# Adaptive-norm transformer block with attention, state-space and gated feed-forward branches

A Trainium2 kernel in Tile, and a series of changes to it. Each change is traced through the code, then its result is given.

Weights stream in through `entries`: `load_to` loads a raw block, and `process_to` either splits it into a high part `wh` and a low part `wl` or folds it into an adaptive-norm vector. `run_jobs` walks one job list; before each job it calls `flush`, processes entries two jobs ahead, traces the job's matmuls, and then calls `advance` so that generators interleave with later jobs. Accumulators live in the PSUM pools `psa` and `pss`, and their evacuations wait in `deferred` as posts. Tile derives every semaphore from the order in which accesses are traced, and pools hand out slots by tag. Attention scratch is different: `att_tile` rotates by hand over columns of the one tile `part`, so there the traced order alone protects the data.

## The inputs

The reference program's inputs, by name, type and shape:

~~~text
x: float32 [1, 256, 2048]
c: float32 [1, 2048]
w_ada: float32 [1, 2048, 12288]
b_ada: float32 [1, 12288]
norm1_g: float32 [1, 2048]
w_in: float32 [1, 2048, 15248]
cq_norm_g: float32 [1, 512]
ckv_norm_g: float32 [1, 256]
kidx_norm_g: float32 [1, 64]
kidx_norm_b: float32 [1, 64]
w_uq: float32 [1, 512, 2048]
w_iq: float32 [1, 512, 1024]
w_uk: float32 [1, 256, 2048]
w_uv: float32 [1, 256, 2048]
rel_bias: float32 [32, 16]
conv_w: float32 [1, 4, 6144]
conv_b: float32 [1, 6144]
dt_bias: float32 [1, 64]
a_log: float32 [1, 64]
d_skip: float32 [1, 64]
ssm_norm_g: float32 [1, 4096]
w_proj_a: float32 [1, 2048, 2048]
w_proj_b: float32 [1, 4096, 2048]
w_out: float32 [1, 2048, 2048]
norm2_g: float32 [1, 2048]
w_gate: float32 [1, 2048, 5632]
w_up: float32 [1, 2048, 5632]
w_down: float32 [1, 5632, 2048]
final_g: float32 [2048]
~~~

## The kernel

This version passes the check below. Parts that the changes do not touch are left out, as marked.

~~~python
from collections import deque
from contextlib import ExitStack
import concourse.bass as bass
import concourse.tile as tile
from concourse import mybir
from concourse._compat import with_exitstack
from concourse.masks import make_identity
F32 = mybir.dt.float32
F32R = mybir.dt.float32r
AF = mybir.ActivationFunctionType
ALU = mybir.AluOpType
PSUM = bass.MemoryType.PSUM
DRAM = bass.MemoryType.DRAM
P = 128
NACC = 4
NSA = 6
LEAD = 5
ORD = 1
AHEAD = 2
PAIRPS = 1
BG = (2, 6, 6, 24, 6)
ADAF = 8
DDP = 0
BGG = 1
EV0 = 1
EV1 = 0
SPOOL = 0
TILEW = True
PARTS = (4, 4, 4, 4)
NS = 40
L = 256
D = 2048
KT = D // P
NH = 16
FF = 5632
FT = FF // P
EPS = 1e-6
NEG = -1e30
LOW = -2e38
GONE = -3e38
C_C, C_N1, C_BADA, C_CQ, C_CKV, C_CW, C_CB, C_SSM, C_N2, C_FIN = 0, 16, 32, 128, 132, 134, 326, 374, 406, 422
NCOLS = 438
@with_exitstack
# ... lines 44 to 65 left out
):
    nc = tc.nc
    act, dve, pool, pe = nc.scalar, nc.vector, nc.gpsimd, nc.tensor
    def open_pool(stack, name, bufs=1, space=None):
        kw = {} if space is None else {"space": space}
        if TILEW and name in ("pa1", "pa2", "pb1", "pb2", "pc", "pf"):
            kw["reuse_waits"] = "tile"
        return stack.enter_context(tc.tile_pool(name=name, bufs=bufs, **kw))
# ... lines 74 to 83 left out
    def ps_side(name):
        return pss.tile([P, 512], F32, tag="ps", name=name)
# ... lines 86 to 91 left out
    def load_to(n):
        while state["loaded"] < min(n, len(entries)):
            e = state["loaded"]
            if e < LEAD:
                raw = part[:, 8 * e : 8 * e + 8].rearrange("p a b -> p (a b)")
            else:
                raw = wp.tile([P, 2048], F32, tag="raw", name=f"raw{e}")
            src = entries[e][0]
            nc.sync.dma_start(raw[:, : src.shape[1]], src)
            raws[e] = raw
            state["loaded"] += 1
    def process_to(n):
        while state["done"] <= n:
            e = state["done"]
            load_to(e + (8 if e < LEAD else 3))
            entries[e][1](raws.pop(e))
            state["done"] += 1
    def advance():
        for _ in range(len(gens)):
            g = gens.popleft()
            try:
                next(g)
                gens.append(g)
            except StopIteration:
                pass
        if serial:
            try:
                next(serial[0])
            except StopIteration:
                serial.popleft()
    def drain():
        while gens or serial:
            advance()
    class Job:
        def __init__(self, src, fn, pre=None, ticks=1, on_pool=False):
            self.on_pool = on_pool
            self.fn, self.pre, self.ticks = fn, pre, ticks
            self.entry = len(entries)
            entries.append((src, self.split))
        def split(self, raw):
            self.wh = wp.tile([P, 16, P], F32R, tag="wh", name=f"wh{self.entry}")
            self.wl = wp.tile([P, 16, P], F32R, tag="wl", name=f"wl{self.entry}")
            whf = self.wh.rearrange("p a b -> p (a b)")
            wlf = self.wl.rearrange("p a b -> p (a b)")
            act.activation(whf, raw, AF.Copy)
            eng = pool if self.on_pool else dve
            eng.tensor_tensor(wlf, raw, whf.bitcast(F32), op=ALU.subtract)
    jobs = []
    def flush():
        while deferred:
            deferred.popleft()[1]()
    def run_jobs():
        for i, job in enumerate(jobs):
            if ORD:
                flush()
            if ORD == 2:
                for _ in range(job.ticks):
                    advance()
            process_to(jobs[min(i + AHEAD, len(jobs) - 1)].entry)
            if job.pre:
                job.pre()
            state["job"] = i
            job.fn(job.wh, job.wl)
            while deferred and deferred[0][0] < i:
                deferred.popleft()[1]()
            if ORD < 2:
                for _ in range(job.ticks):
                    advance()
    def mm3(acc, wh, wl, rhs, first, last):
        pe.matmul(acc, wh, rhs, start=first, stop=last)
        pe.matmul(acc[:, :L], wl, rhs[:, :L], start=False, stop=last, skip_group_check=True)
    accs = {}
    def product_jobs(key, srcs, order, rhs, post, pre=None, ticks=1, pref=None):
# ... lines 165 to 167 left out
        def body(part):
            def fn(wh, wl):
                for t, (m, k) in enumerate(part):
                    n = seen.get(m, 0)
                    if n == 0:
                        if pref:
                            pref(m)
                        while deferred and len(deferred) + len(accs) >= NACC:
                            deferred.popleft()[1]()
                        accs[key, m] = psa.tile([P, 512], F32, tag="acc", name=f"acc_{key}_{m}")
                    acc = accs[key, m]
                    mm3(acc, wh[:, t], wl[:, t], rhs(k), n == 0, n == count[m] - 1)
                    seen[m] = n + 1
                    if n == count[m] - 1:
                        del accs[key, m]
                        deferred.append((state["job"], lambda m=m, acc=acc: post(m, acc)))
            return fn
        for g, src in enumerate(srcs):
            jobs.append(Job(src, body(order[16 * g : 16 * g + 16]), pre if g == 0 else None, ticks))
    def evac(acc, dst):
        lo = tmp.tile([P, L], F32, tag="ev", name="ev", bufs=3)
        act.activation(lo, acc[:, L:], AF.Copy)
        dve.tensor_tensor(dst, acc[:, :L], lo, op=ALU.add)
    def split_act(val, hl):
        act.activation(hl[:, :L], val, AF.Copy)
        dve.tensor_tensor(hl[:, L:], val, hl[:, :L].bitcast(F32), op=ALU.subtract)
    cc = cst.tile([P, NCOLS], F32, name="cc")
    nc.sync.dma_start(cc, cols)
    rw = mxp.tile([P, L], F32, name="rw")
    nc.sync.dma_start(rw, rows.partition_broadcast(P))
    dsk = mxp.tile([P, 32], F32, name="dsk")
# ... lines 199 to 201 left out
    ident = cst.tile([P, P], F32, name="ident")
    make_identity(nc, ident)
    ones = cst.tile([P, P], F32, name="ones")
    pool.memset(ones, 1.0)
    tri = mxp.tile([P, P], F32, name="tri")
    pool.affine_select(tri, ones, [[1, P]], ALU.is_ge, 0.0, base=0, channel_multiplier=-1)
    eps = cst.tile([P, 1], F32, name="eps")
    pool.memset(eps, EPS)
    cact = cst.tile([P, 16], F32, name="cact")
    a1 = cst.tile([P, 16], F32, name="a1")
    s1 = cst.tile([P, 16], F32, name="s1")
    mods = cst.tile([P, 4, 16], F32, name="mods")
    a2 = cst.tile([P, 16], F32, name="a2")
    dt = mxp.tile([P, 2, 64], F32, name="dt")
    acs = mxp.tile([P, 2, 64], F32, name="acs")
    dend = mxp.tile([P, 64], F32, name="dend")
    ctmp = cst.tile([P, 16], F32, name="ctmp")
# ... lines 219 to 222 left out
    d_z = dr.tile([32, P, L], F32, name="d_z")
    d_sa = dr.tile([16, P, L], F32, name="d_sa")
    d_x1 = dr.tile([16, P, L], F32, name="d_x1")
    d_sga = dr.tile([16, P, L], F32, name="d_sga")
    d_sgb = dr.tile([16, P, L], F32, name="d_sgb")
    d_acs = dr.tile([64, L], F32, name="d_acs")
    d_rb = dr.tile([16, 384], F32, name="d_rb")
    d_tz = dr.tile([16, P, 384], F32, name="d_tz")
    def inv_rms(dst, ps, n):
        act.activation(dst, ps, AF.Sqrt, bias=eps[: dst.shape[0]], scale=1.0 / n)
        dve.reciprocal(dst, dst)
    def rms_rows(sums, n, name):
        ps = ps_side(name)
        for c in range(2):
            for i, s in enumerate(sums):
                pe.matmul(
                    ps[:, c : c + 1], s[:, c * P : c * P + P], ones[:, 0:1], start=(i == 0), stop=(i == len(sums) - 1)
                )
        r = tmp.tile([P, 2], F32, tag="rcol", name="rcol")
        inv_rms(r, ps[:, 0:2], n)
        ps = ps_side(name + "b")
        for c in range(2):
            pe.matmul(
                ps[:, c * P : c * P + P], r[:, c : c + 1].to_broadcast([P, P]), ident, start=True, stop=True
            )
        return ps[:, :L]
    h = hp.tile([P, KT, 512], F32R, tag="h", name="h")
    A = {}
    sta, sts, st0 = ExitStack(), ExitStack(), ExitStack()
    pa = open_pool(sta, "pa")
    A["kv"] = pa.tile([P, 2, 512], F32R, name="kvs")
    A["cq"] = pa.tile([P, 4, 512], F32R, name="cqs")
    A["sc"] = pa.tile([P, 384], F32, name="sc")
    pS = open_pool(sts, "ps_part")
    part = pS.tile([P, NS, L], F32, name="part")
    p0 = open_pool(st0, "p0")
    xs0 = p0.tile([P, KT, L], F32, name="xs0")
    for q in range(4):
        nc.sync.dma_start(xs0[:, 4 * q : 4 * q + 4], x[4 * q : 4 * q + 4].rearrange("k p t -> p k t"))
    def norm1():
        sqa = p0.tile([P, L], F32, name="sqa")
        r0 = p0.tile([P, L], F32, name="r0")
        for k in range(KT):
            sq = p0.tile([P, L], F32, tag="sq", name="sq", bufs=2) if k else sqa
            act.activation(sq, xs0[:, k], AF.Square)
            if k:
                pool.tensor_tensor(sqa, sqa, sq, op=ALU.add)
        act.activation(r0, rms_rows([sqa], D, "n1"), AF.Copy)
        return r0
    r0 = norm1()
    def ada1_entries(k0, n):
        w = 256 * n
        per = 2048 // w
        off = 16 * P * 256 * k0
        res = []
        def fn_for(a, b):
            def fn(raw):
                if a == 0:
                    state["acc"] = p0.tile([P, 256 * max(PARTS)], F32, tag="aacc", name=f"aacc{k0}", bufs=2)
                acc = state["acc"][:, :w]
                for k in range(a, b):
                    r = raw[:, w * (k - a) : w * (k - a) + w]
                    if k == 0:
                        dve.tensor_scalar(acc, r, cact[:, 0:1], None, op0=ALU.mult)
                    else:
                        dve.scalar_tensor_tensor(acc, r, cact[:, k : k + 1], acc, op0=ALU.mult, op1=ALU.add)
                if b == KT:
                    finish(acc)
            return fn
        def finish(acc):
            ps = ps_side(f"ada{k0}")
            for b in range(2 * n):
                pe.matmul(ps[:, b : b + 1], acc[:, b * P : b * P + P], ones[:, 0:1], start=True, stop=True)
            sl = slice(k0, k0 + n)
            dve.tensor_tensor(s1[:, sl], ps[:, 0:n], cc[:, C_BADA + k0 : C_BADA + k0 + n], op=ALU.add)
            dve.tensor_tensor(a1[:, sl], ps[:, n : 2 * n], cc[:, C_BADA + 16 + k0 : C_BADA + 16 + k0 + n], op=ALU.add)
            dve.scalar_tensor_tensor(
                a1[:, sl], a1[:, sl], 1.0, cc[:, C_N1 + k0 : C_N1 + k0 + n], op0=ALU.add, op1=ALU.mult
            )
            for k in range(k0, k0 + n):
                val = p0.tile([P, L], F32, tag="hval", name="hval", bufs=2)
                dve.scalar_tensor_tensor(val, xs0[:, k], a1[:, k : k + 1], r0, op0=ALU.mult, op1=ALU.mult)
                act.activation(h[:, k, :L], val, AF.Identity, bias=s1[:, k : k + 1])
                dve.scalar_tensor_tensor(
                    h[:, k, L:], val, s1[:, k : k + 1], h[:, k, :L].bitcast(F32), op0=ALU.add, op1=ALU.subtract
                )
            if k0 + n == KT:
                st0.close()
                open_a1()
        for a in range(0, KT, per):
            b = min(a + per, KT)
            src = ada1[off + P * w * a : off + P * w * b].rearrange("(p f) -> p f", p=P)
            res.append((src, fn_for(a, b)))
        return res
    def ada2_entry(v, half, g):
        def fn(raw):
            if g == 0:
                state["acc2"] = bgp.tile([P, 1024], F32, tag="acc2", name=f"acc2_{v}_{half}")
            a = state["acc2"]
            for j in range(2):
                k = 2 * g + j
                r = raw[:, 1024 * j : 1024 * j + 1024]
                if k == 0:
                    dve.tensor_scalar(a, r, cact[:, 0:1], None, op0=ALU.mult)
                else:
                    dve.scalar_tensor_tensor(a, r, cact[:, k : k + 1], a, op0=ALU.mult, op1=ALU.add)
            if g == 7:
                ps = ps_side(f"ada2_{v}_{half}")
                for b in range(8):
                    pe.matmul(ps[:, b : b + 1], a[:, b * P : b * P + P], ones[:, 0:1], start=True, stop=True)
                o = C_BADA + 16 * (v + 2) + 8 * half
                s = slice(8 * half, 8 * half + 8)
                dve.tensor_tensor(mods[:, v, s], ps[:, 0:8], cc[:, o : o + 8], op=ALU.add)
                if v == 2:
                    o = C_N2 + 8 * half
                    dve.scalar_tensor_tensor(a2[:, s], mods[:, 2, s], 1.0, cc[:, o : o + 8], op0=ALU.add, op1=ALU.mult)
                if v in (0, 3):
                    dve.tensor_scalar(mods[:, v, s], mods[:, v, s], 0.5, None, op0=ALU.mult)
        entries.append((ada2[16 * v + 8 * half + g], fn))
    bg = deque()
    def add_bg(n=1):
        for _ in range(n):
            if bg:
                ada2_entry(*bg.popleft())
    hr = lambda k: h[:, k]
    def full(key, src, post, **kw):
        product_jobs(key, [src], [(0, k) for k in range(KT)], hr, lambda m, acc: post(acc), **kw)
# ... lines 350 to 354 left out
    def att_tile(tag):
        a, n = slots[tag]
        i = turn[tag] = turn.get(tag, -1) + 1
        a += n * (i % (4 if n == 384 else 2))
        return flatpart[:, a : a + n]
    def open_a1():
        p1 = A["t"] = open_pool(sta1, "pa1", 2)
        A["qi"] = p1.tile([P, 8, L], F32, name="qi", bufs=1)
        A["kT"] = p1.tile([P, L], F32, name="kT", bufs=1)
        A["wi"] = p1.tile([P, 2, 16], F32, name="wi", bufs=1)
        A["kd"], A["wi0"], A["lat"] = part[:, 0], part[:, 1], part[:, 2:8]
    def open_a2():
        drain()
        sta1.close()
        A["t"] = open_pool(sta2, "pa2", 2)
        A["o"] = A["t"].tile([P, 16, 512], F32R, name="o", bufs=1)
    def bias_gen():
        pa = A["t"]
        oh = pa.tile([32, 384], F32, tag="oh", name="oh", bufs=1)
        rb = pa.tile([32, 16], F32, tag="rb", name="rb", bufs=1)
# ... lines 375 to 379 left out
        rs = pa.tile([16, 384], F32, tag="rs", name="rs", bufs=1)
# ... lines 381 to 385 left out
    def kd_gen():
# ... lines 387 to 391 left out
        tk = t.tile([P, 4, P], F32, tag="tk", name="tk", bufs=1)
# ... lines 393 to 395 left out
        st = t.tile([P, 2, 6], F32, tag="st", name="st", bufs=1)
        mv = t.tile([P, 2, 2], F32, tag="mv", name="mv", bufs=1)
# ... lines 398 to 403 left out
        v = t.tile([P, 2, 64], F32, tag="spv", name="spv", bufs=1)
        e = t.tile([P, 2, 64], F32, tag="spe", name="spe", bufs=1)
        u = t.tile([P, 2, 64], F32, tag="spu", name="spu", bufs=1)
        w = t.tile([P, 2, 64], F32, tag="spw", name="spw", bufs=1)
# ... lines 408 to 426 left out
        na = t.tile([P, 64], F32, tag="na", name="na", bufs=1)
        act.activation(na, rw[:, 192:256], AF.Exp)
        yield
        da = t.tile([P, 2, 64], F32, tag="da", name="da", bufs=1)
# ... lines 431 to 440 left out
        at = t.tile([64, L], F32, tag="at", name="at", bufs=1)
# ... lines 442 to 446 left out
    def norm_gen():
        t = A["t"]
        lat = A["lat"]
        sq = t.tile([P, 6, L], F32, tag="lsq", name="lsq", bufs=1)
# ... lines 451 to 457 left out
        rr = t.tile([P, 2, L], F32, tag="lrr", name="lrr", bufs=1)
# ... lines 459 to 461 left out
        ri = t.tile([P, 2, 1], F32, tag="ri", name="ri", bufs=1)
# ... lines 463 to 473 left out
        kn = t.tile([P, 2, P], F32, tag="kn", name="kn", bufs=1)
# ... lines 475 to 486 left out
    def index_gen():
        t = A["t"]
        sc, kT, wi = A["sc"], A["kT"], A["wi"]
        for hd in range(NH):
# ... lines 491 to 495 left out
            rl = t.tile([P, 384], F32, tag="rl", name="rl")
# ... lines 497 to 509 left out
        for r in range(8):
            for b, s in ((0, slice(0, 128)), (1, slice(128, 384))):
                m8 = t.tile([P, 8], F32, tag=f"m8{b}", name="m8")
# ... lines 513 to 519 left out
    def add_part(r, k0, n):
        def post(m, acc):
            lo = tmp.tile([P, L], F32, tag="ev", name="ev", bufs=3)
            act.activation(lo, acc[:, L:], AF.Copy)
            v = part[:, m]
            if r == 0 and EV0:
                act.activation(v, acc[:, :L], AF.Copy)
                pool.tensor_tensor(v, v, lo, op=ALU.add)
                return
            if r == 0:
                dve.tensor_tensor(v, acc[:, :L], lo, op=ALU.add)
                return
            pool.tensor_tensor(v, v, lo, op=ALU.add)
            if EV1 and m % EV1 == 0:
                hi = tmp.tile([P, L], F32, tag="ev", name="evh", bufs=3)
                act.activation(hi, acc[:, :L], AF.Copy)
                pool.tensor_tensor(v, v, hi, op=ALU.add)
            else:
                dve.tensor_tensor(v, acc[:, :L], v, op=ALU.add)
            if r < len(PARTS) - 1:
                return
            if m == 1:
                gens.append(bias_gen())
                gens.append(kd_gen())
            elif m == 7:
                gens.append(norm_gen())
            elif m >= 8:
                act.activation(v, v, AF.Tanh, scale=0.5)
                if m % 4 == 3:
                    d, i = (d_sga, m - 11) if m < 24 else (d_sgb, m - 27)
                    nc.sync.dma_start(d[i : i + 4].rearrange("m p t -> p m t"), part[:, m - 3 : m + 1])
        return [(m, k) for m in range(NS) for k in range(k0, k0 + n)], post
    def add_parts():
# ... lines 553 to 562 left out
        def body(tiles):
            def fn(wh, wl):
                for t, (r, m, k, post, n) in enumerate(tiles):
                    c = seen.get((r, m), 0)
                    if c == 0:
                        while deferred and len(deferred) + len(accs) >= NSA:
                            deferred.popleft()[1]()
                        i = state["sacc"] = state.get("sacc", -1) + 1
                        if i % NSA < NACC:
                            accs[r, m] = psa.tile([P, 512], F32, tag="acc", name=f"acc_s{r}_{m}")
                        else:
                            accs[r, m] = pss.tile([P, 512], F32, tag="ps", name=f"acc_s{r}_{m}")
                    acc = accs[r, m]
                    mm3(acc, wh[:, t], wl[:, t], h[:, k], c == 0, c == n - 1)
                    seen[r, m] = c + 1
                    if c == n - 1:
                        del accs[r, m]
                        deferred.append((state["job"], lambda m=m, acc=acc, post=post: post(m, acc)))
            return fn
        entries.extend(adas[0])
        for g in range(len(flat) // 16):
            jobs.append(Job(w_s[g], body(flat[16 * g : 16 * g + 16]), on_pool=SPOOL and g % SPOOL == SPOOL - 1))
            for r in range(len(PARTS) - 1):
                a = starts[r] // 16
                b = a + ADAF
                if a <= g < b:
                    q = adas[r + 1]
                    entries.extend(q[len(q) * (g - a) // (b - a) : len(q) * (g - a + 1) // (b - a)])
    def add_iq():
        def post(m, acc):
            evac(acc, A["qi"][:, m])
        product_jobs(
            "iq", [w_iq[0], w_iq[1]], [(m, k) for m in range(8) for k in range(4)], lambda k: A["cq"][:, k], post
        )
    def add_z(j, ticks=1):
        def post(acc):
            z = tmp.tile([P, L], F32, tag="zv", name="zv")
            th = tmp.tile([P, L], F32, tag="zt", name="zt")
            evac(acc, z)
            act.activation(th, z, AF.Tanh, scale=0.5)
            dve.scalar_tensor_tensor(th, th, 1.0, z, op0=ALU.add, op1=ALU.mult)
            nc.sync.dma_start(d_z[j], th)
        full(f"z{j}", w_z[j], post, ticks=ticks)
    QS = 128.0 ** -0.5
    def head_gen(hd, q, k, v, t1):
        t = A["t"]
        o = A["o"][:, hd]
        i = hd % 2
        ps = ps_side(f"lg{hd}")
        pe.matmul(ps[:, 0:128], q[:, i, 0:128], k[:, i, 0:128], start=True, stop=True)
        pe.matmul(ps[:, 128:384], q[:, i, 128:256], k[:, i], start=True, stop=True)
        bm = att_tile("bm")
        sc = A["sc"]
        pool.tensor_tensor(bm[:, 0:128], t1[:, i, 128:256], sc[:, 0:128], op=ALU.add)
        pool.tensor_tensor(bm[:, 128:384], t1[:, i], sc[:, 128:384], op=ALU.add)
        yield
        lg = att_tile("lg")
        mx = t.tile([P, 4], F32, tag="mx", name="mx")
        for b, s in ((0, slice(0, 128)), (1, slice(128, 384))):
            dve.tensor_tensor_reduce(lg[:, s], ps[:, s], bm[:, s], 1.0, GONE, ALU.add, ALU.max, mx[:, b : b + 1])
        dve.tensor_scalar(mx[:, 0:2], mx[:, 0:2], -1.0, None, op0=ALU.mult)
        for b, s in ((0, slice(0, 128)), (1, slice(128, 384))):
            act.activation(lg[:, s], lg[:, s], AF.Exp, bias=mx[:, b : b + 1], accum_out=mx[:, 2 + b : 3 + b])
        yield
        dve.reciprocal(mx[:, 2:4], mx[:, 2:4])
        for b, s in ((0, slice(0, 128)), (1, slice(128, 384))):
            dve.tensor_scalar(lg[:, s], lg[:, s], mx[:, 2 + b : 3 + b], None, op0=ALU.mult)
        yield
        ps = ps_side(f"pT{hd}")
        for b in range(3):
            pe.transpose(ps[:, b * P : b * P + P], lg[:, b * P : b * P + P], ident)
        pT = att_tile("pT")
        act.activation(pT, ps[:, :384], AF.Copy)
        yield
        ps = ps_side(f"av{hd}")
        pe.matmul(ps[:, 0:128], v[:, 0, i * P : i * P + P], pT[:, 0:128], start=True, stop=True)
        pe.matmul(ps[:, 128:256], v[:, 0, i * P : i * P + P], pT[:, 128:256], start=True, stop=False)
        pe.matmul(ps[:, 128:256], v[:, 1, i * P : i * P + P], pT[:, 256:384], start=False, stop=True)
        yield
        split_act(ps[:, :L], o)
    def add_pair(j):
        def fn(wh, wl):
            flush()
            t = A["t"]
            kv, cq = A["kv"], A["cq"]
            q = att_tile("q").rearrange("p (a b) -> p a b", a=2)
            k = att_tile("k").rearrange("p (a b) -> p a b", a=2)
            v = att_tile("v").rearrange("p (a b) -> p a b", a=2)
            t1 = att_tile("t1").rearrange("p (a b) -> p a b", a=2)
            s = d_tz[2 * j : 2 * j + 2]
            nc.sync.dma_start(t1, bass.AP(s.tensor, s.offset + 127, [[383, P], [P * 384, 2], [1, L]]))
            for i in range(2):
                if i and PAIRPS:
                    acc = ps_side("acc_q")
                else:
                    acc = psa.tile([P, 512], F32, tag="acc", name="acc_q")
                for c in range(4):
                    mm3(acc, wh[:, 4 * i + c], wl[:, 4 * i + c], cq[:, c], c == 0, c == 3)
                lo = tmp.tile([P, L], F32, tag="ev", name="ev", bufs=3)
                act.activation(lo, acc[:, L:], AF.Copy, scale=QS)
                dve.scalar_tensor_tensor(q[:, i], acc[:, :L], QS, lo, op0=ALU.mult, op1=ALU.add)
            for i in range(2):
                if i and PAIRPS:
                    acc = ps_side("acc_k")
                else:
                    acc = psa.tile([P, 512], F32, tag="acc", name="acc_k")
                for c in range(2):
                    mm3(acc, wh[:, 8 + 2 * i + c], wl[:, 8 + 2 * i + c], kv[:, c], c == 0, c == 1)
                evac(acc, k[:, i])
            acc = psa.tile([P, 512], F32, tag="acc", name="acc_v")
            whv = wh.rearrange("p a b -> p (a b)")
            wlv = wl.rearrange("p a b -> p (a b)")
            for s in range(2):
                a = acc[:, s * L : s * L + L]
                for c in range(2):
                    vh = whv[:, 1536 + c * L : 1536 + c * L + L]
                    vl = wlv[:, 1536 + c * L : 1536 + c * L + L]
                    khi = kv[:, c, s * P : s * P + P]
                    klo = kv[:, c, L + s * P : L + s * P + P]
                    pe.matmul(a, khi, vh, start=(c == 0), stop=False)
                    pe.matmul(a, khi, vl, start=False, stop=False)
                    pe.matmul(a, klo, vh, start=False, stop=(c == 1))
            act.activation(v.rearrange("p a b -> p (a b)"), acc, AF.Copy)
            for i in range(2):
                gens.append(head_gen(2 * j + i, q, k, v, t1))
        jobs.append(Job(w_att[j], fn, ticks=2))
    def add_pa(m, pre=None):
        def post(_, acc):
            sa = tmp.tile([P, L], F32, tag="zt", name="sa")
            evac(acc, sa)
            dve.scalar_tensor_tensor(sa, A.pop(("sga", m)), 1.0, sa, op0=ALU.add, op1=ALU.mult)
            nc.sync.dma_start(d_sa[m], sa)
        def pref(_):
            sg = A["sga", m] = tmp.tile([P, L], F32, tag="zv", name="sgar")
            nc.sync.dma_start(sg, d_sga[m])
        product_jobs(f"pa{m}", [w_pa[m]], [(m, k) for k in range(KT)], lambda k: A["o"][:, k], post, pre=pre, pref=pref)
    stb = ExitStack()
    stb2 = ExitStack()
    B = {}
    def open_b():
        drain()
        flush()
        sta2.close()
        sts.close()
        sta.close()
        B["p"] = open_pool(stb, "pb1")
        B["pb"] = B["p"].tile([P, 16, L], F32, name="pbacc")
# ... lines 710 to 712 left out
        B["u"] = [t.tile([P, 3 + L], F32, name=f"u{i}") for i in range(2)]
        for u in B["u"]:
            pool.memset(u[:, 0:3], 0.0)
    def conv_post(g, i):
        j = 4 * g + i if i < 4 else (32 + g if i == 4 else 40 + g)
        def post(acc):
            t = B["t"]
            u = B["u"][i % 2]
            if i == 0:
                while len(serial) > 1:
                    advance()
                B["xc"] = t.tile([P, 4, L], F32, tag="xc", name="xc", bufs=2)
                B["bc"] = t.tile([P, 2, L], F32, tag="bc", name="bc", bufs=1)
                B["ar"] = t.tile([P, 8, L], F32, tag="ar", name="ar", bufs=1)
                nc.sync.dma_start(B["ar"], d_acs[8 * g : 8 * g + 8].partition_broadcast(P))
            evac(acc, u[:, 3:])
            c = t.tile([P, L], F32, tag="cv", name="cv", bufs=2)
            th = t.tile([P, L], F32, tag="ct", name="ct", bufs=1)
            w = lambda k: cc[:, C_CW + 48 * k + j : C_CW + 48 * k + j + 1]
            act.activation(c, u[:, 3:], AF.Identity, scale=w(3), bias=cc[:, C_CB + j : C_CB + j + 1])
            for k in range(3):
                dve.scalar_tensor_tensor(c, u[:, k : k + L], w(k), c, op0=ALU.mult, op1=ALU.add)
            act.activation(th, c, AF.Tanh)
            dst = B["xc"][:, i] if i < 4 else B["bc"][:, i - 4]
            dve.scalar_tensor_tensor(dst, th, 1.0, c, op0=ALU.add, op1=ALU.mult)
            if i == 5:
                serial.append(ssd_gen(g, B["xc"], B["bc"], B["ar"]))
        return post
    def ssd_gen(g, xc, bc, ar):
        t = B["t"]
        hs = slice(8 * g, 8 * g + 8)
        px = [ps_side("px0"), ps_side("px1")]
        for c in range(2):
            for j in range(4):
                pe.transpose(px[c][:, j * P : j * P + P], xc[:, j, c * P : c * P + P], ident)
        pcb = ps_side("pcb")
        for c in range(2):
            s = slice(c * P, c * P + P)
            pe.matmul(pcb[:, s], bc[:, 0, s], bc[:, 1, s], start=True, stop=True)
        pe.transpose(pcb[:, 256:384], bc[:, 0, 0:P], ident)
        cbm = t.tile([P, 2, P], F32, tag="cbm", name="cbm", bufs=1)
        bt = t.tile([P, P], F32, tag="bt", name="bt", bufs=1)
        xd = t.tile([P, 2, 512], F32, tag="xd", name="xd", bufs=1)
        cd = t.tile([P, 8, P], F32, tag="cd", name="cd", bufs=1)
        act.activation(cd, ar[:, :, 128:256], AF.Exp)
        yield
        dd = ar
        for i in range(8):
            for c in range(2):
                a = acs[:, c, 8 * g + i : 8 * g + i + 1]
                s = dd[:, i, c * P : c * P + P]
                (pool if c and DDP else dve).tensor_scalar(s, s, a, a, op0=ALU.min, op1=ALU.subtract)
        ddf = dd.rearrange("p a b -> p (a b)")
        act.activation(ddf, ddf, AF.Exp)
        yield
        for c in range(2):
            dve.tensor_tensor(
# ... lines 770 to 774 left out
        dve.tensor_tensor(cbm, pcb[:, :L].rearrange("p (c t) -> p c t", c=2), tri[:, None, :].to_broadcast([P, 2, P]), op=ALU.mult)
        act.activation(bt, pcb[:, 256:384], AF.Copy)
        xe = t.tile([P, 512], F32, tag="xe", name="xe", bufs=1)
        pool.tensor_tensor(
            xe.rearrange("p (h q) -> p h q", h=8),
            xd[:, 0].rearrange("p (h q) -> p h q", h=8),
# ... lines 781 to 784 left out
        for c in range(2):
            s = slice(c * P, c * P + P)
            dve.tensor_tensor(dd[:, :, s], dd[:, :, s], cbm[:, c][:, None, :].to_broadcast([P, 8, P]), op=ALU.mult)
        dve.tensor_tensor(cd, cd, bc[:, 1, 128:256][:, None, :].to_broadcast([P, 8, P]), op=ALU.mult)
        yield
        pst = ps_side("pst")
        pe.matmul(pst, bt, xe, start=True, stop=True)
        st = t.tile([P, 512], F32, tag="xe", name="sta", bufs=1)
        act.activation(st, pst, AF.Copy)
        yield
        sqa = t.tile([P, L], F32, tag="ysqa", name="ysqa", bufs=1)
        def load_z(j):
            z = t.tile([P, L], F32, tag="zr", name="zr", bufs=2)
            nc.sync.dma_start(z, d_z[4 * g + j])
            return z
        def finish(j, py, z):
            y = xc[:, j]
            dve.scalar_tensor_tensor(y, y, dsk[:, 4 * g + j : 4 * g + j + 1], py[:, :L], op0=ALU.mult, op1=ALU.add)
            pool.tensor_tensor(y, y, z, op=ALU.mult)
            sq = sqa if j == 0 else tmp.tile([P, L], F32, tag="zt", name="ysq")
            act.activation(sq, y, AF.Square, scale=0.5)
            if j:
                pool.tensor_tensor(sqa, sqa, sq, op=ALU.add)
# ... lines 808 to 827 left out
        y = B["y"][g] = B["p"].tile([P, 4, 512], F32R, tag="y", name="y", bufs=4)
# ... lines 829 to 837 left out
    ssm_half = mxp.tile([P, 32], F32, name="ssm_half")
    dve.tensor_scalar(ssm_half, cc[:, C_SSM : C_SSM + 32], 0.5, None, op0=ALU.mult)
    def add_conv(g, i, pre=None):
        full(f"cv{g}_{i}", w_ssm[6 * g + i], conv_post(g, i), pre=pre, ticks=3 if g < 3 else 2)
    def add_pb(q, mp, pre=None, ticks=1):
        def post(m, acc):
            lo = tmp.tile([P, L], F32, tag="ev", name="ev", bufs=3)
            act.activation(lo, acc[:, L:], AF.Copy)
            pb = B["pb"][:, m]
            if q == 0:
                dve.tensor_tensor(pb, acc[:, :L], lo, op=ALU.add)
                return
            pool.tensor_tensor(pb, pb, lo, op=ALU.add)
            dve.tensor_tensor(pb, acc[:, :L], pb, op=ALU.add)
            if q == 3:
                merge(m, pb)
        def rhs(k):
            g = 2 * q + k // 4
            while g not in B["done"]:
                advance()
            return B["y"][g][:, k % 4]
        order = [(2 * mp + m, k) for m in range(2) for k in range(8)]
        product_jobs(f"pb{q}_{mp}", [w_pb[8 * q + mp]], order, rhs, post, pre=pre, ticks=ticks, pref=merge_load if q == 3 else None)
    Cc = {}
    def open_c():
        drain()
        stb2.close()
        Cc["p"] = open_pool(stb, "pc")
        Cc["mg"] = Cc["p"].tile([P, 16, 512], F32R, name="mg")
        Cc["sgb"] = {}
    def merge_load(m):
        sg = tmp.tile([P, L], F32, tag="zv", name="sgr")
        sa = tmp.tile([P, L], F32, tag="zt", name="sar")
        nc.sync.dma_start(sg, d_sgb[m])
        nc.sync.dma_start(sa, d_sa[m])
        Cc["ld", m] = sg, sa
    def merge(m, pb):
        sg, sa = Cc.pop(("ld", m))
        dve.scalar_tensor_tensor(pb, sg, 1.0, pb, op0=ALU.add, op1=ALU.mult)
        pool.tensor_tensor(pb, pb, sa, op=ALU.add)
        split_act(pb, Cc["mg"][:, m])
        Cc["done"] = m
    def sum_squares(pool_, val, first, last, key):
        sq = tmp.tile([P, L], F32, tag="zv", name="sqs")
        act.activation(sq, val, AF.Square)
        if last:
            key["last"] = sq
        elif first:
            key["acc"] = pool_.tile([P, L], F32, tag="ssq", name="ssq") if pool_ else key["x2"][:, 16]
            pool.tensor_copy(key["acc"], sq)
        else:
            pool.tensor_tensor(key["acc"], key["acc"], sq, op=ALU.add)
    def add_out(m):
        def rhs(k):
            if k > Cc["done"]:
                flush()
            return Cc["mg"][:, k]
        def pref(_):
            if m == 0:
                Cc["x1"] = B["pb"]
            nc.sync.dma_start(Cc["x1"][:, m], x[m])
        def post(_, acc):
            x1 = Cc["x1"][:, m]
            lo = tmp.tile([P, L], F32, tag="ev", name="ev", bufs=3)
            act.activation(lo, acc[:, L:], AF.Copy, scale=mods[:, 0, m : m + 1])
            pool.tensor_tensor(x1, x1, lo, op=ALU.add)
            dve.scalar_tensor_tensor(x1, acc[:, :L], mods[:, 0, m : m + 1], x1, op0=ALU.mult, op1=ALU.add)
            nc.sync.dma_start(d_x1[m], x1)
            sum_squares(Cc["p"], x1, m == 0, m == 15, Cc)
        product_jobs(f"out{m}", [w_out[m]], [(m, k) for k in range(KT)], rhs, post, pref=pref)
    Fd = {}
    stf = ExitStack()
    def norm2():
        flush()
        drain()
        r = rms_rows([Cc["acc"], Cc["last"]], D, "n2")
        h2 = Fd["h2"] = hp.tile([P, KT, 512], F32R, tag="h", name="h2")
        for k in range(KT):
            val = Cc["x1"][:, k]
            dve.scalar_tensor_tensor(val, val, a2[:, k : k + 1], r, op0=ALU.mult, op1=ALU.mult)
            act.activation(h2[:, k, :L], val, AF.Identity, bias=mods[:, 1, k : k + 1])
            dve.scalar_tensor_tensor(
                h2[:, k, L:], val, mods[:, 1, k : k + 1], h2[:, k, :L].bitcast(F32), op0=ALU.add, op1=ALU.subtract
            )
        stb.close()
        stmx.close()
        Fd["p"] = open_pool(stf, "pf")
        Fd["act"] = Fd["p"].tile([P, FT, 512], F32R, name="ffact")
    NK = 3
    def gu_post(m, acc):
        i = m // 2
        if m % 2 == 0:
            Fd["g"] = tmp.tile([P, L], F32, tag="zv", name="gv")
# ... lines 931 to 933 left out
        u = tmp.tile([P, L], F32, tag="zt", name="uv")
        th = tmp.tile([P, L], F32, tag="ev", name="th", bufs=3)
        act.activation(th, g, AF.Tanh, scale=0.5)
        evac(acc, u)
        dve.scalar_tensor_tensor(g, th, 1.0, g, op0=ALU.add, op1=ALU.mult)
        dve.tensor_tensor(u, u, g, op=ALU.mult)
        split_act(u, Fd["act"][:, i])
    def add_gu_first():
        order = [(m, k) for k in range(KT) for m in range(2 * NK)]
        def body(tiles):
            def fn(wh, wl):
                for t, (m, k) in enumerate(tiles):
                    if k == 0:
                        kw = dict(tag="acc") if m < NACC else dict(tag="ps")
                        accs["g", m] = (psa if m < NACC else pss).tile([P, 512], F32, name=f"acc_g{m}", **kw)
                    mm3(accs["g", m], wh[:, t], wl[:, t], Fd["h2"][:, k], k == 0, k == KT - 1)
                    if k == KT - 1:
                        acc = accs.pop(("g", m))
                        deferred.append((state["job"], lambda m=m, acc=acc: gu_post(m, acc)))
            return fn
        for g in range(2 * NK):
            jobs.append(Job(w_gu[g], body(order[16 * g : 16 * g + 16]), norm2 if g == 0 else None))
    def add_gu(i):
        product_jobs(
            f"gu{i}", [w_gu[2 * i], w_gu[2 * i + 1]], [(2 * i + m, k) for m in range(2) for k in range(KT)],
            lambda k: Fd["h2"][:, k], gu_post,
        )
    def add_down():
        def pref(m):
            if m == 0:
                Fd["x2"] = hp.tile([P, 32, L], F32, tag="h", name="x2")
            nc.sync.dma_start(Fd["x2"][:, m], d_x1[m])
        def post(m, acc):
            x2 = Fd["x2"][:, m]
            lo = tmp.tile([P, L], F32, tag="ev", name="ev", bufs=3)
            act.activation(lo, acc[:, L:], AF.Copy, scale=mods[:, 3, m : m + 1])
            pool.tensor_tensor(x2, x2, lo, op=ALU.add)
            dve.scalar_tensor_tensor(x2, acc[:, :L], mods[:, 3, m : m + 1], x2, op0=ALU.mult, op1=ALU.add)
            sum_squares(None, x2, m == 0, m == 15, Fd)
            act.activation(x2, x2, AF.Copy, scale=cc[:, C_FIN + m : C_FIN + m + 1])
        product_jobs(
            "dn", [w_dn[g] for g in range(44)], [(m, k) for m in range(16) for k in range(FT)],
# ... lines 976 to 978 left out
    bg.extend((v, half, g) for v in (0, 2, 1) for half in range(2) for g in range(8))
    zs = iter(range(32))
    add_parts()
    add_iq()
    class Spread:
        def __init__(self, jobs_, n):
            self.jobs, self.n, self.i = jobs_, n, 0
        def __call__(self):
            a, b = self.n * self.i // self.jobs, self.n * (self.i + 1) // self.jobs
            add_bg(b - a)
            self.i += 1
    sp = Spread(8, BG[0])
    for i in range(8):
        add_z(next(zs))
        sp()
    first_pair = len(jobs)
    sp = Spread(20, BG[1])
    for j in range(8):
        add_pair(j)
        sp()
        add_z(next(zs), ticks=2)
        sp()
    for _ in range(4):
        add_z(next(zs))
        sp()
    sp = Spread(16, BG[2])
    for m in range(16):
        add_pa(m, pre=drain if m == 0 else None)
        sp()
    pbs = iter([(q, mp) for q in range(4) for mp in range(8)])
    nz = 20
    sp = Spread(48, BG[3])
    for g in range(8):
        for i in range(6):
            add_conv(g, i, pre=open_b if g == 0 and i == 0 else None)
            sp()
            if i % 2:
                if g < 4 and nz < 32:
                    add_z(next(zs))
                    nz += 1
                elif g >= 4:
                    add_pb(*next(pbs))
        if g >= 4:
            add_pb(*next(pbs))
    sp = Spread(16, BG[4])
    for q, mp in pbs:
# ... lines 1025 to 1037 left out
    add_down()
    def hook(job, fn):
        old = job.pre
        def pre():
            if old:
                old()
            fn()
        job.pre = pre
    hook(jobs[NS], lambda: (flush(), drain()))
    hook(jobs[NS + 2], lambda: (flush(), gens.append(index_gen())))
    hook(jobs[first_pair], open_a2)
    run_jobs()
    flush()
    drain()
    rp = rms_rows([Fd["acc"], Fd["last"]], D, "nf")
    r = Fd["x2"][:, 17]
    act.activation(r, rp, AF.Copy)
    for i, (a, b) in enumerate(((0, 3), (3, 6), (11, 16), (6, 9), (9, 11))):
        eng = pool if a == 11 else dve
        v = Fd["x2"][:, a:b]
        eng.tensor_tensor(v, v, r[:, None, :].to_broadcast([P, b - a, L]), op=ALU.mult)
        (nc.scalar if i % 2 else nc.sync).dma_start(out[a:b].rearrange("m p t -> p m t"), v)
    stf.close()
def _pack(inputs):
# ... lines 1062 to 1065 left out
    def tiles(w):
        k, m = w.shape
        return w.reshape(k // P, P, m // P, P).transpose(2, 1, 0, 3).reshape(m // P, P, -1)
# ... lines 1069 to 1074 left out
    arr = {}
    arr["x"] = f("x")[0].T.reshape(KT, P, L)
    arr["cols"] = np.concatenate(
        [
# ... lines 1079 to 1136 left out
_INS = [
# ... lines 1138 to 1140 left out
def kernel(**inputs):
# ... lines 1142 to 1147 left out
    for name in _INS:
        a = packed[name]
        arrays[f"in_{name}_dram"] = a
        args.append(nc.dram_tensor(f"in_{name}_dram", a.shape, mybir.dt.from_np(a.dtype), kind="ExternalInput").ap())
    args.append(nc.dram_tensor("out_0_dram", (16, P, L), F32, kind="ExternalOutput").ap())
# ... lines 1153 to 1158 left out
~~~

## The check

Each version is built for the chip and then run in the instruction-level simulator with its race detector on. The run must end, and the outputs must be finite and agree with the reference within bounds. A version can fail by a data race (a PSUM bank conflict among them), a semaphore race, a deadlock, NaN or inf, wrong values, a read of memory that it has not written, or a refusal by the build. The simulator fills memory that was never written with NaN and refuses most reads of bytes that still belong to an earlier tile. Tile gives a tile its slot at its first write; tiles of one tag take their slots in the order in which the code first writes them, while other ready work may be reordered; a deadlock over slots is found when the kernel is built.

## Change 1, to the kernel above

~~~diff
--- before.py
+++ after.py
@@ -15,6 +15,9 @@
 NACC = 4
 NSA = 6
 LEAD = 5
+PRIO = 400
+PRIO2 = 400
+RELU = 1
 ORD = 1
 AHEAD = 2
 PAIRPS = 1
@@ -260,13 +263,13 @@
     for q in range(4):
         nc.sync.dma_start(xs0[:, 4 * q : 4 * q + 4], x[4 * q : 4 * q + 4].rearrange("k p t -> p k t"))
     def norm1():
+        r0 = p0.tile([P, L], F32, name="r0")
+        sq = p0.tile([P, L], F32, name="sq")
         sqa = p0.tile([P, L], F32, name="sqa")
-        r0 = p0.tile([P, L], F32, name="r0")
         for k in range(KT):
-            sq = p0.tile([P, L], F32, tag="sq", name="sq", bufs=2) if k else sqa
-            act.activation(sq, xs0[:, k], AF.Square)
+            act.activation(sq if k else sqa, xs0[:, k], AF.Square)
             if k:
-                pool.tensor_tensor(sqa, sqa, sq, op=ALU.add)
+                dve.tensor_tensor(sqa, sqa, sq, op=ALU.add)
         act.activation(r0, rms_rows([sqa], D, "n1"), AF.Copy)
         return r0
     r0 = norm1()
@@ -287,7 +290,8 @@
                     else:
                         dve.scalar_tensor_tensor(acc, r, cact[:, k : k + 1], acc, op0=ALU.mult, op1=ALU.add)
                 if b == KT:
-                    finish(acc)
+                    with tc.high_priority(PRIO):
+                        finish(acc)
             return fn
         def finish(acc):
             ps = ps_side(f"ada{k0}")
@@ -761,9 +765,12 @@
             for c in range(2):
                 a = acs[:, c, 8 * g + i : 8 * g + i + 1]
                 s = dd[:, i, c * P : c * P + P]
+                if RELU:
+                    act.activation(s, s, AF.Relu, bias=a, scale=-1.0)
+                    continue
                 (pool if c and DDP else dve).tensor_scalar(s, s, a, a, op0=ALU.min, op1=ALU.subtract)
         ddf = dd.rearrange("p a b -> p (a b)")
-        act.activation(ddf, ddf, AF.Exp)
+        act.activation(ddf, ddf, AF.Exp, scale=-1.0 if RELU else 1.0)
         yield
         for c in range(2):
             dve.tensor_tensor(
@@ -878,6 +885,8 @@
         split_act(pb, Cc["mg"][:, m])
         Cc["done"] = m
     def sum_squares(pool_, val, first, last, key):
+        if first:
+            act.activation(ctmp[:, 0:1], eps, AF.Sqrt)
         sq = tmp.tile([P, L], F32, tag="zv", name="sqs")
         act.activation(sq, val, AF.Square)
         if last:
@@ -898,9 +907,7 @@
             nc.sync.dma_start(Cc["x1"][:, m], x[m])
         def post(_, acc):
             x1 = Cc["x1"][:, m]
-            lo = tmp.tile([P, L], F32, tag="ev", name="ev", bufs=3)
-            act.activation(lo, acc[:, L:], AF.Copy, scale=mods[:, 0, m : m + 1])
-            pool.tensor_tensor(x1, x1, lo, op=ALU.add)
+            dve.scalar_tensor_tensor(x1, acc[:, L:], mods[:, 0, m : m + 1], x1, op0=ALU.mult, op1=ALU.add)
             dve.scalar_tensor_tensor(x1, acc[:, :L], mods[:, 0, m : m + 1], x1, op0=ALU.mult, op1=ALU.add)
             nc.sync.dma_start(d_x1[m], x1)
             sum_squares(Cc["p"], x1, m == 0, m == 15, Cc)
@@ -908,9 +915,12 @@
     Fd = {}
     stf = ExitStack()
     def norm2():
-        flush()
-        drain()
-        r = rms_rows([Cc["acc"], Cc["last"]], D, "n2")
+        with tc.high_priority(PRIO2):
+            flush()
+            drain()
+            r = rms_rows([Cc["acc"], Cc["last"]], D, "n2")
+            norm2_rest(r)
+    def norm2_rest(r):
         h2 = Fd["h2"] = hp.tile([P, KT, 512], F32R, tag="h", name="h2")
         for k in range(KT):
             val = Cc["x1"][:, k]
@@ -965,9 +975,7 @@
             nc.sync.dma_start(Fd["x2"][:, m], d_x1[m])
         def post(m, acc):
             x2 = Fd["x2"][:, m]
-            lo = tmp.tile([P, L], F32, tag="ev", name="ev", bufs=3)
-            act.activation(lo, acc[:, L:], AF.Copy, scale=mods[:, 3, m : m + 1])
-            pool.tensor_tensor(x2, x2, lo, op=ALU.add)
+            dve.scalar_tensor_tensor(x2, acc[:, L:], mods[:, 3, m : m + 1], x2, op0=ALU.mult, op1=ALU.add)
             dve.scalar_tensor_tensor(x2, acc[:, :L], mods[:, 3, m : m + 1], x2, op0=ALU.mult, op1=ALU.add)
             sum_squares(None, x2, m == 0, m == 15, Fd)
             act.activation(x2, x2, AF.Copy, scale=cc[:, C_FIN + m : C_FIN + m + 1])
@@ -1052,7 +1060,7 @@
     rp = rms_rows([Fd["acc"], Fd["last"]], D, "nf")
     r = Fd["x2"][:, 17]
     act.activation(r, rp, AF.Copy)
-    for i, (a, b) in enumerate(((0, 3), (3, 6), (11, 16), (6, 9), (9, 11))):
+    for i, (a, b) in enumerate(((0, 1), (1, 4), (4, 7), (11, 16), (7, 10), (10, 11))):
         eng = pool if a == 11 else dve
         v = Fd["x2"][:, a:b]
         eng.tensor_tensor(v, v, r[:, None, :].to_broadcast([P, b - a, L]), op=ALU.mult)
~~~

The change raises the priority of `finish` and `norm2`, builds the decay from Relu, moves some adds to the vector engine, adds an early Sqrt into `ctmp`, and re-slices the output. Two things are to be checked: whether tiles first written under `tc.high_priority` get their slots without a cycle, and whether Relu followed by Exp at `scale=-1.0` leaves in `dd` the values of the min-and-subtract form.

`finish(acc)` first writes one `ps` tile and an `hval` tile per `k`. It is traced inside `process_to`, and with `ORD` at 1 `run_jobs` calls `flush()` just before. Each part has 4 `k` per `m`, so a 16-tile job completes 4 accumulators and leaves none open. Every earlier `ps` tile therefore has its readers traced, and none of them needs this `finish`. For its slot, an `hval` tile waits only for the reads of `val` two rounds back. In `norm2`, `inv_rms` reads the `n2` tile before `n2b` is first written. Raised priority chooses among ready work, and tiles of one tag keep code order, so no wait closes a circle.

The ScalarE page of the Trainium skill gives an activation as func(scale * in + bias). `act.activation(s, s, AF.Relu, bias=a, scale=-1.0)` thus leaves max(a - s, 0). The vector form left min(s, a) - a, which is its exact negative, with the same `[P, 1]` column `a`. Exp at `scale=-1.0` receives the same exponent, so `dd` holds the same decay.

Verdict: it passes the check.

Result: the version passed the check.

## Change 2, to the kernel above

~~~diff
--- before.py
+++ after.py
@@ -685,7 +685,7 @@
             act.activation(v.rearrange("p a b -> p (a b)"), acc, AF.Copy)
             for i in range(2):
                 gens.append(head_gen(2 * j + i, q, k, v, t1))
-        jobs.append(Job(w_att[j], fn, ticks=2))
+        jobs.append(Job(w_att[j], fn))
     def add_pa(m, pre=None):
         def post(_, acc):
             sa = tmp.tile([P, L], F32, tag="zt", name="sa")
@@ -996,7 +996,7 @@
     for j in range(8):
         add_pair(j)
         sp()
-        add_z(next(zs), ticks=2)
+        add_z(next(zs))
         sp()
     for _ in range(4):
         add_z(next(zs))
~~~

The change gives each `add_pair` job, and each `add_z` job paired with one, a single call of `advance` after it instead of two. Two things are to be checked: whether each `head_gen` emits its last read of `q`, `k`, `v` and `t1` before `att_tile` hands the same columns to a later pair, and whether the `bm`, `lg` and `pT` columns stay unreused until their last reads.

`head_gen` has five `yield` lines. Its first step reads `q`, `k` and `t1`; its fifth reads `v` in the `av` matmuls. `v` takes all 512 columns of `acc`, so `att_tile` rotates it over 2 places, and pair j + 2 gets pair j's columns. A pair job and its `add_z` job now give two `advance` calls, so pair j's heads have made four steps when pair j + 2's `fn` runs. That `fn` traces `act.activation(v.rearrange("p a b -> p (a b)"), acc, AF.Copy)` over those columns before pair j's fifth step is traced. Tile keeps traced order, so pair j's `av` matmuls read pair j + 2's `v`. Pairs 0 to 5, 12 of the 16 heads, are hit.

`bm`, `lg` and `pT` are 384 wide, with 4 places for two heads a pair, so pair j + 2 reuses them too, four steps behind. Their last reads are one, two and one steps after their writes, so these hold. The accesses to `v` are all ordered and initialised; `o` simply receives finite, wrong sums.

Verdict: it gives wrong values.

Result: the version gave wrong values.

~~~text
output 0 (1, 256, 2048): relative error 9.850e-01 (under 2e-2 is asked for); farthest at (0, 23, 1455): 3.1823861598968506 for -5.541941165924072
~~~

## Change 3, on top of change 1

~~~diff
--- before.py
+++ after.py
@@ -22,7 +22,7 @@
 AHEAD = 2
 PAIRPS = 1
 BG = (2, 6, 6, 24, 6)
-ADAF = 8
+ADAF = 10
 DDP = 0
 BGG = 1
 EV0 = 1
@@ -263,13 +263,13 @@
     for q in range(4):
         nc.sync.dma_start(xs0[:, 4 * q : 4 * q + 4], x[4 * q : 4 * q + 4].rearrange("k p t -> p k t"))
     def norm1():
+        sqa = p0.tile([P, L], F32, name="sqa")
         r0 = p0.tile([P, L], F32, name="r0")
-        sq = p0.tile([P, L], F32, name="sq")
-        sqa = p0.tile([P, L], F32, name="sqa")
         for k in range(KT):
-            act.activation(sq if k else sqa, xs0[:, k], AF.Square)
+            sq = p0.tile([P, L], F32, tag="sq", name="sq", bufs=2) if k else sqa
+            act.activation(sq, xs0[:, k], AF.Square)
             if k:
-                dve.tensor_tensor(sqa, sqa, sq, op=ALU.add)
+                pool.tensor_tensor(sqa, sqa, sq, op=ALU.add)
         act.activation(r0, rms_rows([sqa], D, "n1"), AF.Copy)
         return r0
     r0 = norm1()
@@ -294,17 +294,24 @@
                         finish(acc)
             return fn
         def finish(acc):
-            ps = ps_side(f"ada{k0}")
-            for b in range(2 * n):
-                pe.matmul(ps[:, b : b + 1], acc[:, b * P : b * P + P], ones[:, 0:1], start=True, stop=True)
-            sl = slice(k0, k0 + n)
-            dve.tensor_tensor(s1[:, sl], ps[:, 0:n], cc[:, C_BADA + k0 : C_BADA + k0 + n], op=ALU.add)
-            dve.tensor_tensor(a1[:, sl], ps[:, n : 2 * n], cc[:, C_BADA + 16 + k0 : C_BADA + 16 + k0 + n], op=ALU.add)
-            dve.scalar_tensor_tensor(
-                a1[:, sl], a1[:, sl], 1.0, cc[:, C_N1 + k0 : C_N1 + k0 + n], op0=ALU.add, op1=ALU.mult
-            )
+            for j, m in ((0, n),):
+                ps = ps_side(f"ada{k0}_{j}")
+                for b in range(j, j + m):
+                    for i in range(2):
+                        a = acc[:, (n * i + b) * P : (n * i + b + 1) * P]
+                        c = i * n + b - j
+                        pe.matmul(ps[:, c : c + 1], a, ones[:, 0:1], start=True, stop=True)
+                o = k0 + j
+                sl = slice(o, o + m)
+                dve.tensor_tensor(s1[:, sl], ps[:, 0:m], cc[:, C_BADA + o : C_BADA + o + m], op=ALU.add)
+                dve.tensor_tensor(
+                    a1[:, sl], ps[:, n : n + m], cc[:, C_BADA + 16 + o : C_BADA + 16 + o + m], op=ALU.add
+                )
+                dve.scalar_tensor_tensor(
+                    a1[:, sl], a1[:, sl], 1.0, cc[:, C_N1 + o : C_N1 + o + m], op0=ALU.add, op1=ALU.mult
+                )
             for k in range(k0, k0 + n):
-                val = p0.tile([P, L], F32, tag="hval", name="hval", bufs=2)
+                val = p0.tile([P, L], F32, tag="hval", name="hval", bufs=4)
                 dve.scalar_tensor_tensor(val, xs0[:, k], a1[:, k : k + 1], r0, op0=ALU.mult, op1=ALU.mult)
                 act.activation(h[:, k, :L], val, AF.Identity, bias=s1[:, k : k + 1])
                 dve.scalar_tensor_tensor(
@@ -588,7 +595,7 @@
             jobs.append(Job(w_s[g], body(flat[16 * g : 16 * g + 16]), on_pool=SPOOL and g % SPOOL == SPOOL - 1))
             for r in range(len(PARTS) - 1):
                 a = starts[r] // 16
-                b = a + ADAF
+                b = a + max(1, (starts[r + 1] - starts[r]) // 16 * ADAF // 10)
                 if a <= g < b:
                     q = adas[r + 1]
                     entries.extend(q[len(q) * (g - a) // (b - a) : len(q) * (g - a + 1) // (b - a)])
~~~

The change restores the pool-engine sum in `norm1`, rewrites `finish` around a one-pass loop, gives `hval` four buffers, and spreads the `adas` entries over all jobs of a part. Two things are to be checked: whether `finish` writes a part's `h` columns before `body` reads them, and whether `p0`, with four `hval` and two `sq` buffers, fits in SBUF with the other open pools.

Each part has 160 tiles, or 10 jobs, so `b` is now `a + 10`. With n at 4, `per` is 2 and `adas[r + 1]` has 8 entries; its last slice, `q[7:8]`, is added at `g` equal to `a + 9`, ahead of job `a + 10`'s own entry. Iteration `a + 8` calls `process_to` up to that entry, so `finish` is traced two jobs before `body` reads the new columns. Inside `finish`, `j` is 0 and `m` is n, so `c` is `i * n + b`: `s1` takes columns 0 to 3 and `a1` columns 4 to 7. The loop then writes both halves of `h` for every `k` of the part.

Per partition, `p0` holds `xs0` 16 KiB, `sqa` 1, `r0` 1, `sq` 2, `aacc` 8 and `hval` 4, which is 32 KiB. `pa2` holds `o` of 16 × 512 × 4 bytes, also 32 KiB, and `mx` besides. Both stand on the open pools `pa` and `ps_part`, which only `open_b` closes. `p0` thus needs no more room than `pa2` has in the version it starts from.

Verdict: it passes the check.

Result: the version passed the check.

## Change 4, to the kernel above

~~~diff
--- before.py
+++ after.py
@@ -652,20 +652,14 @@
             s = d_tz[2 * j : 2 * j + 2]
             nc.sync.dma_start(t1, bass.AP(s.tensor, s.offset + 127, [[383, P], [P * 384, 2], [1, L]]))
             for i in range(2):
-                if i and PAIRPS:
-                    acc = ps_side("acc_q")
-                else:
-                    acc = psa.tile([P, 512], F32, tag="acc", name="acc_q")
+                acc = psa.tile([P, 512], F32, tag="acc", name="acc_q")
                 for c in range(4):
                     mm3(acc, wh[:, 4 * i + c], wl[:, 4 * i + c], cq[:, c], c == 0, c == 3)
                 lo = tmp.tile([P, L], F32, tag="ev", name="ev", bufs=3)
                 act.activation(lo, acc[:, L:], AF.Copy, scale=QS)
                 dve.scalar_tensor_tensor(q[:, i], acc[:, :L], QS, lo, op0=ALU.mult, op1=ALU.add)
             for i in range(2):
-                if i and PAIRPS:
-                    acc = ps_side("acc_k")
-                else:
-                    acc = psa.tile([P, 512], F32, tag="acc", name="acc_k")
+                acc = psa.tile([P, 512], F32, tag="acc", name="acc_k")
                 for c in range(2):
                     mm3(acc, wh[:, 8 + 2 * i + c], wl[:, 8 + 2 * i + c], kv[:, c], c == 0, c == 1)
                 evac(acc, k[:, i])
~~~

The change takes both `acc_q` and both `acc_k` accumulators of a pair from `psa` under tag `acc`, where the second of each came from `ps_side`. Two things are to be checked: whether every earlier `acc` tile has its readers emitted so that `acc_v` can obtain a slot, and whether `flush` at the start of `fn` leaves no earlier job's accumulator holding an `acc` slot.

A pair's `fn` now takes five `acc` tiles in order: two `acc_q`, two `acc_k`, one `acc_v`. After the 8 matmuls of each `acc_q` come `act.activation(lo, acc[:, L:], AF.Copy, scale=QS)` and a vector instruction reading `acc[:, :L]`. After the 4 matmuls of each `acc_k`, `evac(acc, k[:, i])` reads both halves. Every one of these reads is traced before the next tile's first matmul. They wait for their own matmuls, for an `ev` slot whose reader is the following vector instruction, and for columns of `q` or `k` whose earlier uses are already traced, from pair 2 on the reads in step one of an earlier pair's heads. None waits for a later `acc` tile, so `acc_v` obtains a slot.

The job before a pair is an `add_z` job with one `m` and 16 values of `k`. Its sixteenth product deletes the entry of `accs` and appends a post. `flush` empties `deferred`, and the post's `evac(acc, z)` reads both halves of that tile. Earlier pairs read their accumulators inside their own `fn`. No earlier `acc` tile is left without traced readers.

Verdict: it passes the check.

Result: the version passed the check.
